# A change to a kernel

A Trainium2 kernel in Tile. Each change is traced through the code before it is run; then its result is given, and at the end why.

## The inputs

From the reference program:

~~~python
D_MODEL = 2048
BATCH = 1
SEQ = 256
DEPTH = 1
DEC_BATCH = 8
DEC_SEQ = 4
PAST_LEN = 2048
PAGE_SIZE = 128
D_RNN = D_MODEL // 2
RNN_BLOCKS = 16
RNN_BW = D_RNN // RNN_BLOCKS
CONV_W = 4
LRU_C = 8.0
D_GMLP = D_MODEL // 2
CHUNK = 128
GMLP_GROUPS = 8
GMLP_GW = D_GMLP // GMLP_GROUPS
D_FF = 5632
ALPHA = (2.0 * DEPTH) ** 0.25
BETA = (8.0 * DEPTH) ** -0.25
LN_EPS = 1e-5
N_MOD = 9
IN_COLS = 2 * D_RNN + 2 * D_GMLP + 2 * D_MODEL
kernel_name = "hybrid_rglru_chunkgmlp_macaron_decode_step"
_drawn_inputs = setup_inputs
def setup_inputs(seed: int = 0) -> dict:
    key = jax.random.key(seed)
    ks = jax.random.split(key, 32)
    f32 = jnp.float32
    L = DEPTH
    def nrm(k, shape, scale):
        return jax.random.normal(k, shape, f32) * scale
    a8 = jax.random.uniform(ks[20], (L, D_RNN), f32, 0.9, 0.999)
    a = a8 ** (1.0 / LRU_C)
    lam = jnp.log(a) - jnp.log1p(-a)
    return {
        'x_prompt': nrm(ks[0], (BATCH, SEQ, D_MODEL), 1.0),
        'x_sample': nrm(ks[1], (DEC_BATCH, DEC_SEQ, D_MODEL), 1.0),
        'state_conv': nrm(ks[2], (L, DEC_BATCH, CONV_W - 1, D_RNN), 1.0),
        'state_h': nrm(ks[3], (L, DEC_BATCH, D_RNN), 0.5),
        'c_prompt': nrm(ks[4], (BATCH, D_MODEL), 1.0),
        'c_sample': nrm(ks[5], (DEC_BATCH, D_MODEL), 1.0),
        'w_ada': nrm(ks[6], (L, D_MODEL, N_MOD * D_MODEL), 0.5 * D_MODEL ** -0.5),
        'b_ada': nrm(ks[7], (L, N_MOD * D_MODEL), 0.02),
        'ffn1_w_gu': nrm(ks[8], (L, D_MODEL, 2 * D_FF), D_MODEL ** -0.5),
        'ffn1_w_down': nrm(ks[9], (L, D_FF, D_MODEL), BETA * D_FF ** -0.5),
        'ffn2_w_gu': nrm(ks[10], (L, D_MODEL, 2 * D_FF), D_MODEL ** -0.5),
        'ffn2_w_down': nrm(ks[11], (L, D_FF, D_MODEL), BETA * D_FF ** -0.5),
        'w_in': nrm(ks[12], (L, D_MODEL, IN_COLS), D_MODEL ** -0.5),
        'conv_w': nrm(ks[13], (L, CONV_W, D_RNN), CONV_W ** -0.5),
        'conv_b': nrm(ks[14], (L, D_RNN), 0.02),
        'lru_wa': nrm(ks[15], (L, RNN_BLOCKS, RNN_BW, RNN_BW), RNN_BW ** -0.5),
        'lru_ba': nrm(ks[16], (L, D_RNN), 0.02),
        'lru_wx': nrm(ks[17], (L, RNN_BLOCKS, RNN_BW, RNN_BW), RNN_BW ** -0.5),
        'lru_bx': nrm(ks[18], (L, D_RNN), 0.02),
        'lru_lambda': lam,
        'gmlp_ln_g': 1.0 + nrm(ks[21], (L, D_GMLP), 0.02),
        'gmlp_ln_b': nrm(ks[22], (L, D_GMLP), 0.02),
        'gmlp_ws': nrm(ks[23], (L, GMLP_GROUPS, CHUNK, CHUNK), CHUNK ** -0.5),
        'gmlp_bs': 1.0 + nrm(ks[24], (L, GMLP_GROUPS, CHUNK), 0.1),
        'w_pa': nrm(ks[25], (L, D_RNN, D_MODEL), D_RNN ** -0.5),
        'w_pb': nrm(ks[26], (L, D_GMLP, D_MODEL), D_GMLP ** -0.5),
        'w_out': nrm(ks[27], (L, D_MODEL, D_MODEL), BETA * D_MODEL ** -0.5),
        'ln_g': 1.0 + nrm(ks[28], (L, 3, D_MODEL), 0.02),
        'ln_b': nrm(ks[29], (L, 3, D_MODEL), 0.02),
    }
def setup_inputs(seed=0):
    import zlib
    import numpy as np
    out = dict(_drawn_inputs(seed))
    spreads = {}
    factors = {'lru_ba': 8.0, 'lru_bx': 7.461, 'gmlp_ln_g': 2.747, 'gmlp_ln_b': 2.827, 'gmlp_bs': 6.547}
    for name, (base, spread) in spreads.items():
        noise = np.random.default_rng([zlib.crc32(name.encode()), seed]).standard_normal(out[name].shape)
        drawn = base * np.exp(spread * noise) if base else spread * noise
        out[name] = __import__('jax').numpy.asarray(drawn.astype(out[name].dtype))
    for name, factor in factors.items():
        out[name] = (out[name] * factor).astype(out[name].dtype)
    return out
~~~

## The kernel

This version passes the check below. Parts that the changes do not touch are left out, as marked.

~~~python
from contextlib import ExitStack
import numpy as np
import concourse.bass as bass
import concourse.tile as tile
from concourse import mybir
from concourse._compat import with_exitstack
from concourse.masks import make_identity
F32 = mybir.dt.float32
F32R = mybir.dt.float32r
AF = mybir.ActivationFunctionType
ALU = mybir.AluOpType
P = 128
D = 2048
KD = D // P
SEQ = 256
DB, DS = 8, 4
NS = DB * DS
T = SEQ + NS
DR = 1024
KR = DR // P
DFF = 5632
JF = DFF // P
JH = JF // 2
CW = 4
G = 8
CH = 128
NC = 1 + DB
NM = 9
CB = 8
ALPHA = 2.0 ** 0.25
EPS = 1e-5
LRU_C = 8.0
XP = SEQ + CW - 1
NXP = XP + DB * (DS + CW - 1)
TTS = ((0, 0, P, 0), (P, P, P, 0), (T - P, SEQ, NS, P - NS))
PLACES = ((0, 320), (16, 320), (8, 320))
UP, UO = 320, 16
TP = 320
KFIRST = 3
def gu_order(first):
    order = []
    if first:
        for f, n in Ada.FIRST:
            order += [(k, a) for j in range(JH) for a in (j, JF + j) for k in range(f, f + n)]
    for half in range(1 if first else 0, 2):
        js = list(range(half * JH, (half + 1) * JH))
        groups = [js[:KFIRST]] + [[j] for j in js[KFIRST:]] if half == 0 else [[j] for j in js]
        for g in groups:
            accs = [a for j in g for a in (j, JF + j)]
            if len(g) > 1:
                order += [(k, a) for k in range(KD) for a in accs]
            else:
                order += [(k, a) for a in accs for k in range(KD)]
    return order
def down_order():
    return [(k, o) for half in range(2) for o in range(KD) for k in range(half * JH, (half + 1) * JH)]
XR, GR, GU, GV, GA, GB = 0, KR, 2 * KR, 3 * KR, 4 * KR, 4 * KR + KD
IN_FIRST = [XR, XR + 1, GV, GV + 1, GV + 2, GV + 3]
def in_order():
    rest = [XR + i for i in range(2, KR)] + [GV + i for i in range(4, KR)] + [GR + i for i in range(KR)]
    rest += [GU + i for i in range(KR)]
    for m in range(KD):
        rest += [GA + m, GB + m]
    return [(k, o) for k in range(KD) for o in IN_FIRST] + [(k, o) for o in rest for k in range(KD)]
def ab_order():
    return [(k, o) for m in range(KD) for o in (m, KD + m) for k in range(KR)]
def out_order():
    return [(k, o) for half in range(2) for o in range(KD) for k in range(half * KR, (half + 1) * KR)]
def relay(w, order):
    k, n = w.shape
    v = w.reshape(k // P, P, n // P, P)
    idx = np.array(order)
    b = v[idx[:, 0], :, idx[:, 1], :]
    return np.ascontiguousarray(b.reshape(-1, CB, P, P).transpose(0, 2, 1, 3).reshape(-1, P, CB * P))
def cols(v):
    v = np.asarray(v)
    return np.ascontiguousarray(v.reshape(v.shape[:-1] + (-1, P)).transpose((v.ndim,) + tuple(range(v.ndim - 1)) + (v.ndim - 1,)))
class Ada:
    FIRST = ((0, 1), (1, 2), (3, 3), (6, 4), (10, 6))
    VECTORS = (2, 3, 4, 5, 6, 7, 8)
    def __init__(self, k):
        self.k = k
        self.pieces, self.vectors = 0, -1
        self.steps = self.run()
    @classmethod
    def groups(cls):
        out = []
        for f, n in cls.FIRST:
            if n < 3:
                out.append([[(0, f, n), (1, f, n)]])
            else:
                w = n if n < 5 else n // 2
                out.append([[(v, f + i, w)] for v in range(2) for i in range(0, n, w)])
        return out + [[[(v, 4 * j, 4)] for j in range(4)] for v in cls.VECTORS]
    @classmethod
    def units(cls, groups):
        ks = 4 // len(groups)
        return [[(i * ks + q, g) for g in range(len(groups)) for q in range(ks)] for i in range(KD // ks)]
    @classmethod
    def layout(cls, w):
        w = w.reshape(KD, P, NM * KD, P)
        out = {}
        for n, groups in enumerate(cls.groups()):
            cut = [np.concatenate([w[:, :, v * KD + t:v * KD + t + m] for v, t, m in g], axis=2) for g in groups]
            units = [np.stack([cut[g][k].reshape(P, -1) for k, g in u], axis=1) for u in cls.units(groups)]
            per = 512 // units[0].shape[2]
            out[f"w_ada{n}"] = np.stack([np.concatenate(units[i:i + per], axis=1) for i in range(0, len(units), per)])
        return out
    def product(self, n, groups):
        k, nc = self.k, self.k.nc
        dram = k.I[f"w_ada{n}"]
        units = self.units(groups)
        width = dram.shape[3]
        per = 512 // width
        ps = k.aux.tile([P, 512], F32, tag="aux", name=f"ada{n}")
        raws, done = {}, 0
        while done < len(units):
            m = min(k.batch if n else 1, len(units) - done)
            for i in range(done, done + m):
                if i % per == 0:
                    raws[i // per] = raw = k.stage(f"wa{n}_{i}", 4 * per, width)
                    for h in range(per):
                        nc.sync.dma_start(raw[:, 4 * h:4 * h + 4, :], dram[i // per][:, 4 * h:4 * h + 4, :])
            if n == 0:
                k.warm((14, 2, 3, 2)[done])
            for q, i in enumerate(reversed(range(done, done + m))):
                for j, (kk, _) in enumerate(units[i]):
                    mm = nc.tensor.matmul(ps[32 * j:32 * j + 32, :width], k.cT[:, kk, :],
                                          raws[i // per][:, 4 * (i % per) + j, :],
                                          start=(done + q == 0), stop=(done + q == len(units) - 1))
                    if k.pin:
                        k.tc.keep_in_program_order(mm)
            done += m
            if done < len(units):
                yield m
        sb = k.tmp.tile([P, 512], F32, tag="adas", name=f"adas{n}", bufs=1)
        nc.scalar.copy(sb[:, :width], ps[:, :width])
        tp = k.aux.tile([P, 4, 4, 32], F32, tag="aux", name=f"adat{n}")
        for c in range(width // P):
            nc.tensor.transpose(tp[:, c, :, :].rearrange("p j n -> p (j n)"), sb[:, c * P:(c + 1) * P], k.ident)
        if n == 0:
            k.warm(4)
        ks = 4 // len(groups)
        if ks == 4:
            (_, t, t1), (_, _, _) = groups[0]
            mod = k.mod01[:, :, t:t + t1, :]
            bias = k.b_ada[:, :2, t:t + t1].unsqueeze(3).to_broadcast([P, 2, t1, NC])
            parts = tp[:, :2 * t1, :, :NC].rearrange("p (v m) q n -> p v m n q", v=2)
            for v in range(2):
                nc.vector.tensor_reduce(mod[:, v], parts[:, v], mybir.AxisListType.X, ALU.add)
            nc.vector.tensor_tensor(mod, mod, bias, ALU.add)
            return m
        for g, parts in enumerate(groups):
            c = 0
            for v, t, t1 in parts:
                mod = k.mods[v][:, t:t + t1, :]
                for q in range(ks):
                    other = mod if q else k.b_ada[:, v, t:t + t1].unsqueeze(2).to_broadcast([P, t1, NC])
                    nc.vector.tensor_tensor(mod, tp[:, c:c + t1, g * ks + q, :NC], other, ALU.add)
                if v in (2, 8):
                    nc.vector.tensor_scalar(mod, mod, 0.5, None, ALU.mult)
                c += t1
        return m
    def run(self):
        for n, groups in enumerate(self.groups()):
            m = yield from self.product(n, groups)
            if n < len(self.FIRST):
                self.pieces += 1
            else:
                self.vectors = self.VECTORS[n - len(self.FIRST)]
            yield m
    def step(self):
        return next(self.steps, 1)
    def until_piece(self, n):
        while self.pieces < n:
            next(self.steps)
    def until(self, v):
        while self.vectors < v:
            next(self.steps)
class Stream:
    def __init__(self, k, name, dram):
        self.k, self.name, self.dram = k, name, dram
        self.i = self.loaded = 0
        self.parts = []
    def split(self, pin_high=False, pin_low=False):
        k, nc, c = self.k, self.k.nc, self.loaded
        self.loaded += 1
        n = f"{self.name}{c}"
        raw = k.wp.tile([P, CB * P], F32, tag="raw", name=f"r_{n}", bufs=4)
        nc.sync.dma_start(raw, self.dram[c])
        wh = k.wp.tile([P, CB * P], F32R, tag="wh", name=f"h_{n}", bufs=3)
        wl = k.wp.tile([P, CB * P], F32R, tag="wl", name=f"l_{n}", bufs=3)
        i = nc.scalar.copy(wh, raw)
        if pin_high:
            k.tc.keep_in_program_order(i)
        self.parts.append((wh, wl))
        def low():
            i = nc.vector.tensor_tensor(wl, raw, wh.bitcast(F32), ALU.subtract)
            if pin_low:
                k.tc.keep_in_program_order(i)
        return low
    def next(self):
        k = self.k
        b = self.i % CB
        if b == 0:
            k.tick()
            if not self.parts:
                with k.tc.high_priority(offset=k.ahead):
                    self.split(k.ahead < 30)()
            self.wh, self.wl = self.parts.pop(0)
        self.i += 1
        s = slice(b * P, (b + 1) * P)
        return self.wh[:, s], self.wl[:, s]
class Kernel:
    def __init__(self, ctx, tc, I, O):
        self.tc, self.nc = tc, tc.nc
        self.I, self.O = I, O
        pool = lambda **kw: ctx.enter_context(tc.tile_pool(**kw))
        self.const = pool(name="const", bufs=1)
        self.wp = pool(name="wp", bufs=2)
        self.act = pool(name="act", bufs=1)
        self.tmp = pool(name="tmp", bufs=2)
        self.mm = pool(name="mm", bufs=6, space=bass.MemoryType.PSUM)
        self.aux = pool(name="aux", bufs=2, space=bass.MemoryType.PSUM)
        self.n = 0
        self.debt, self.rate = 0.0, 0.0
        self.batch = 2
        self.later = []
        self.pin = False
        self.ada = None
        self.ahead = 0
    def tick(self):
        self.debt += self.rate
        while self.debt >= self.batch:
            self.debt -= self.ada.step()
        if self.later:
            f = self.later.pop(0)
            if f:
                f()
    def warm(self, n):
        ps = self.acc()
        for _ in range(n):
            self.tc.keep_in_program_order(self.nc.tensor.matmul(ps[:, :P], self.ones, self.ones, start=True, stop=True))
    def uid(self):
        self.n += 1
        return self.n
    def acc(self):
        return self.mm.tile([P, 512], F32, tag="mm", name=f"mm{self.uid()}")[:, :T]
    def tt(self, dtype=F32):
        return self.act.tile([P, TP], dtype, tag="t", name=f"t{self.uid()}", bufs=48)[:, :T]
    def place(self, stage):
        first, pitch = PLACES[stage]
        self.us2 = self.u[:, first:first + 2 * KD * pitch].rearrange("p (k h t) -> p k h t", h=2, t=pitch)
    def block(self, ps, st, x, first, last):
        nc = self.nc
        wh, wl = st.next()
        nc.tensor.matmul(ps, wh, x[0], start=first, stop=False)
        nc.tensor.matmul(ps, wh, x[1], start=False, stop=False)
        nc.tensor.matmul(ps, wl, x[0], start=False, stop=last)
    def gemm(self, ps, st, xs):
        for k, x in enumerate(xs):
            self.block(ps, st, x, k == 0, k == len(xs) - 1)
    def gemm_k_outer(self, accs, st, xs):
        for k, x in enumerate(xs):
            for ps in accs:
                self.block(ps, st, x, k == 0, k == len(xs) - 1)
    def split(self, x, new):
        nc = self.nc
        hi = new(F32R)
        lo = new(F32R)
        nc.scalar.copy(hi, x)
        nc.vector.tensor_tensor(lo, x, hi.bitcast(F32), ALU.subtract)
        return hi, lo
    @staticmethod
    def smp(ap):
        return ap.rearrange("p (b t) -> p b t", t=DS)
    @staticmethod
    def per(ap, n=DS):
        return ap.unsqueeze(2).to_broadcast([P, DB, n])
    def modulate(self, z, k, scale, shift):
        nc = self.nc
        u = self.tmp.tile([P, T], F32, tag="w", name=f"u32_{self.uid()}", bufs=4)
        us = self.smp(u[:, SEQ:])
        eng = nc.gpsimd if k else nc.vector
        eng.tensor_tensor(us, self.smp(z[:, SEQ:]), self.per(scale[:, k, 1:]), ALU.mult)
        eng.tensor_tensor(us, us, self.per(shift[:, k, 1:]), ALU.add)
        hi, lo = self.us2[:, k, 0, :T], self.us2[:, k, 1, :T]
        if k == 0:
            nc.scalar.activation(hi[:, :SEQ], z[:, :SEQ], AF.Identity, bias=shift[:, k, 0:1], scale=scale[:, k, 0:1])
            nc.scalar.copy(hi[:, SEQ:], u[:, SEQ:])
        nc.vector.tensor_scalar(u[:, :SEQ], z[:, :SEQ], scale[:, k, 0:1], shift[:, k, 0:1], ALU.mult, ALU.add)
        if k:
            nc.scalar.copy(hi, u)
        nc.vector.tensor_tensor(lo, u, hi.bitcast(F32), ALU.subtract)
        return hi, lo
    def normalise(self, which, scale, shift, mean, rstd, nxt):
        self.place(1 + which)
        nc, y, u = self.nc, self.y, self.us2
        wide = lambda a, n: a.unsqueeze(1).to_broadcast([P, n, a.shape[1]])
        def samples(k, n):
            z = y[:, k:k + n, SEQ:]
            if k:
                nc.vector.tensor_tensor(z, z, wide(mean[1][:, SEQ:], n), ALU.subtract)
                nc.vector.tensor_tensor(z, z, wide(rstd[1][:, SEQ:], n), ALU.mult)
            v = self.tmp.tile([P, KD, NS], F32, tag="adas", name=f"us{which}_{k}", bufs=1)[:, :n, :]
            v4, z4 = (a.rearrange("p k (b t) -> p k b t", t=DS) for a in (v, z))
            per = lambda a: a[:, k:k + n, 1:].unsqueeze(3).to_broadcast([P, n, DB, DS])
            nc.vector.tensor_tensor(v4, z4, per(scale), ALU.mult)
            nc.vector.tensor_tensor(v4, v4, per(shift), ALU.add)
            hi, lo = u[:, k:k + n, 0, SEQ:T], u[:, k:k + n, 1, SEQ:T]
            nc.scalar.copy(hi, v)
            nc.vector.tensor_tensor(lo, v, hi.bitcast(F32), ALU.subtract)
        def prompt(k):
            c = T if k == 0 else SEQ
            z = y[:, k, :c]
            nc.vector.tensor_tensor(z, z, mean[k > 0][:, :c], ALU.subtract)
            nc.vector.tensor_tensor(z, z, rstd[k > 0][:, :c], ALU.mult)
            z = y[:, k, :SEQ]
            v = self.tmp.tile([P, T], F32, tag="w", name=f"v{which}_{k}", bufs=4)[:, :SEQ]
            sc, sh = scale[:, k, 0:1], shift[:, k, 0:1]
            hi, lo = u[:, k, 0, :SEQ], u[:, k, 1, :SEQ]
            if k < 2:
                nc.scalar.activation(hi, z, AF.Identity, bias=sh, scale=sc)
                if k == 0:
                    samples(0, 1)
                nc.vector.tensor_scalar(v, z, sc, sh, ALU.mult, ALU.add)
            else:
                nc.scalar.activation(v, z, AF.Identity, bias=sh, scale=sc)
                nc.scalar.copy(hi, v)
            nc.vector.tensor_tensor(lo, v, hi.bitcast(F32), ALU.subtract)
        groups = {0: 1, 1: 3, 4: KD - 4}
        self.later = [None] * KD
        for k in range(KD):
            if k in groups and k:
                samples(k, groups[k])
            prompt(k)
            if k == 0:
                nxt.split(True, True)()
            self.later.append(lambda k=k: self.ln_residual(k, which))
        return [(u[:, k, 0, :T], u[:, k, 1, :T]) for k in range(KD)]
    def residual(self, o, ps, gate):
        nc = self.nc
        y = self.y
        t = self.tmp.tile([P, NS], F32, tag="rs", name=f"rs{self.uid()}", bufs=2)
        nc.vector.tensor_tensor(self.smp(t), self.smp(ps[:, SEQ:]), self.per(gate[:, o, 1:]), ALU.mult)
        nc.vector.scalar_tensor_tensor(y[:, o, :SEQ], ps[:, :SEQ], gate[:, o, 0:1], y[:, o, :SEQ], ALU.mult, ALU.add)
        nc.vector.tensor_tensor(y[:, o, SEQ:], y[:, o, SEQ:], t, ALU.add)
    def ln_begin(self):
        self.sum, self.sq, self.shift = self.tt(), self.tt(), None
    def ln_stats(self, o):
        nc, y = self.nc, self.y
        add = lambda out, a, b: nc.vector.tensor_tensor(out, a, b, ALU.add)
# ... lines 353 to 363 left out
        for t in (range(5) if o == 4 else (o,)):
# ... lines 365 to 370 left out
            q = self.tmp.tile([P, T], F32, tag="w", name=f"q{self.uid()}", bufs=4)
# ... lines 372 to 374 left out
    def ln_end(self):
        nc = self.nc
        keep = self.tc.keep_in_program_order
        self.pin = True
        self.batch = 2
        self.ada.step()
        self.batch = 1
        mom, mean = (self.acc(), self.acc()), self.acc()
        for ps, x in zip(mom, (self.sum, self.sq)):
            for i, (s, _, _, _) in enumerate(TTS):
                keep(nc.tensor.matmul(ps[:, i:i + 1], x[:, s:s + P], self.ones[:, 0:1], start=True, stop=True))
        keep(nc.tensor.matmul(mean, self.ones, self.sum, start=True, stop=True))
        self.ada.step()
        var = self.tmp.tile([P, 3], F32, tag="mv", name=f"mv{self.uid()}", bufs=2)
        sq = self.tmp.tile([P, 3], F32, tag="msq", name=f"msq{self.uid()}", bufs=2)
        nc.scalar.activation(sq, mom[0][:, :3], AF.Square)
        nc.vector.tensor_tensor(sq, mom[1][:, :3], sq, ALU.subtract)
        nc.vector.tensor_scalar(sq, sq, 0.0, EPS, ALU.max, ALU.add)
        nc.gpsimd.tensor_tensor(var, sq, self.mhalf[:, :3], ALU.pow)
        ps = self.acc()
        for i, (_, d, n, s) in enumerate(TTS):
            keep(nc.tensor.matmul(ps[:, d:d + n], var[:, i:i + 1].to_broadcast([P, P]), self.ident[:, s:s + n],
                                  start=True, stop=True))
        out = []
        for x in (mean, ps):
            sb = self.tmp.tile([P, T], F32, tag="w", name=f"ln{self.uid()}", bufs=4)
            nc.scalar.copy(sb, x)
            out.append((x, sb))
        self.ada.step()
        self.pin, self.batch = False, 4
        return out
    def inv_std(self, mv):
        nc = self.nc
        nc.vector.tensor_scalar(mv[:, :, 1], mv[:, :, 1], EPS, None, ALU.add)
        nc.gpsimd.tensor_tensor(mv[:, :, 1], mv[:, :, 1], self.mhalf[:, :mv.shape[1]], ALU.pow)
    def ln_mod(self, which, sh, sc):
        nc = self.nc
        scale = self.tmp.tile([P, KD, NC], F32, tag="lsc", name=f"lsc{which}", bufs=1)
        shift = self.tmp.tile([P, KD, NC], F32, tag="lsh", name=f"lsh{which}", bufs=1)
        wide = lambda a: a.unsqueeze(2).to_broadcast([P, KD, NC])
        nc.vector.tensor_tensor(scale, self.mods[sc], wide(self.ln_g[:, which, :]), ALU.mult)
        nc.vector.tensor_tensor(shift, self.mods[sc], wide(self.ln_b[:, which, :]), ALU.mult)
        nc.vector.tensor_tensor(shift, shift, self.mods[sh], ALU.add)
        return scale, shift
    def ln_residual(self, o, which):
        i = self.nc.scalar.activation(self.y[:, o, :], self.y[:, o, :], AF.Identity,
                                      bias=self.ln_ab[:, which, o:o + 1], scale=self.ln_ag[:, which, o:o + 1])
        self.tc.keep_in_program_order(i)
    def ffn(self, name, us, gate, after=None):
        nc = self.nc
        gu, dn = self.streams[f"{name}_gu"], self.streams[f"{name}_down"]
        def glu(g, v):
            s = self.tmp.tile([P, T], F32, tag="w", name=f"silu{self.uid()}", bufs=4)
            nc.scalar.activation(s, g, AF.Silu)
            nc.vector.tensor_tensor(s, s, v, ALU.mult)
            return self.split(s, self.tt)
        for half in range(2):
            hs = []
            n = JH
            if half == 1 and name == "f1":
                self.decay()
            if half == 0 and us is None:
                hs = self.first_half(gu, glu)
                us = self.us
                n = 0
            elif half == 0:
                self.batch = 4
                accs = [self.acc() for _ in range(2 * KFIRST)]
                self.gemm_k_outer(accs, gu, us)
                for j in range(KFIRST):
                    hs.append(glu(accs[2 * j], accs[2 * j + 1]))
                n -= KFIRST
            for _ in range(n):
                g = self.acc()
                self.gemm(g, gu, us)
                v = self.acc()
                self.gemm(v, gu, us)
                hs.append(glu(g, v))
            if half == 1:
                self.ln_begin()
            else:
                self.ada.until(8 if name == "f2" else 2)
            for o in range(KD):
                ps = self.acc()
                self.gemm(ps, dn, hs)
                if half == 1 and after and o == KD - 1:
                    with self.tc.high_priority(offset=self.ahead):
                        after.split()()
                        after.split()()
                self.residual(o, ps, gate)
                if half == 1:
                    self.ln_stats(o)
    def first_half(self, gu, glu):
        nc = self.nc
        self.us, hs = [], []
        part = {}
        pieces = Ada.FIRST
        for c, (f, n) in enumerate(pieces):
            self.ada.until_piece(c + 1)
            low = gu.split(True, True) if c == 0 else None
            for k in range(f, f + n):
                self.us.append(self.modulate(self.y[:, k, :], k, self.mods[1], self.mods[0]))
            if low:
                low()
            if c + 1 < len(pieces):
                steps = len(Ada.units(Ada.groups()[c + 1]))
                self.rate = steps / (0.8 * JH * 2 * n / CB)
            else:
                self.rate = 0.22
                self.batch = 4
            for j in range(JH):
                done = []
                for q in range(2):
                    ps = self.acc()
                    self.gemm(ps, gu, self.us[f:f + n])
                    if c == 0:
                        part[j, q] = self.tt()
                        if q == 0:
                            nc.scalar.copy(part[j, q], ps)
                        else:
                            nc.vector.tensor_copy(part[j, q], ps)
                    else:
                        nc.vector.tensor_tensor(part[j, q], part[j, q], ps, ALU.add)
                self.ahead = min(400, self.ahead + 5)
                if j == 1 and c + 1 < len(pieces):
                    f1, n1 = pieces[c + 1]
                    self.tc.keep_in_program_order(nc.sync.dma_start(self.y[:, f1:f1 + n1, :], self.I["x"][:, f1:f1 + n1, :]))
                if c + 1 == len(pieces):
                    hs.append(glu(part[j, 0], part[j, 1]))
        for k in range(KD):
            self.tc.keep_in_program_order(nc.scalar.mul(self.y[:, k, :], self.y[:, k, :], ALPHA))
        self.load_params()
        return hs
    def load_consts(self):
        nc, c, I = self.nc, self.const, self.I
        self.ident = c.tile([P, P], F32, name="ident")
        make_identity(nc, self.ident)
        self.ones = c.tile([P, P], F32, name="ones")
        nc.gpsimd.memset(self.ones, 1.0 / D)
        self.mhalf = c.tile([P, 4], F32, name="mhalf")
        nc.gpsimd.memset(self.mhalf, -0.5)
        self.cT = c.tile([P, KD, 32], F32, name="cT")
        nc.gpsimd.memset(self.cT, 0.0)
        cc = self.tt()[:, :KD * NC].rearrange("p (k n) -> p k n", n=NC)
        nc.sync.dma_start(cc, I["c"])
        nc.scalar.activation(self.cT[:, :, :NC], cc, AF.Silu)
        self.y = self.act.tile([P, KD, T], F32, name="y")
        self.u = self.act.tile([P, 2 * KD * UP + UO], F32R, name="u")
        self.place(0)
        n = Ada.FIRST[0][1]
        nc.scalar.dma_start(self.y[:, :n, :], I["x"][:, :n, :])
        self.b_ada = c.tile([P, NM, KD], F32, name="b_ada")
        nc.scalar.dma_start(self.b_ada, I["b_ada"])
        for v in (1, 4, 7):
            nc.vector.tensor_scalar(self.b_ada[:, v, :], self.b_ada[:, v, :], 1.0, None, ALU.add)
        self.mod01 = c.tile([P, 2, KD, NC], F32, name="mod01")
        self.mods = [self.mod01[:, 0], self.mod01[:, 1]] + [c.tile([P, KD, NC], F32, name=f"mod{v}") for v in range(2, NM)]
    def load_params(self):
        nc, c, I = self.nc, self.const, self.I
        keep = self.tc.keep_in_program_order
        self.ln_g = c.tile([P, 3, KD], F32, name="ln_g")
        keep(nc.gpsimd.dma_start(self.ln_g, I["ln_g"]))
        self.ln_b = c.tile([P, 3, KD], F32, name="ln_b")
        keep(nc.gpsimd.dma_start(self.ln_b, I["ln_b"]))
        self.ln_ag = c.tile([P, 2, KD], F32, name="ln_ag")
        self.ln_ab = c.tile([P, 2, KD], F32, name="ln_ab")
        nc.vector.tensor_scalar(self.ln_ag, self.ln_g[:, :2, :], ALPHA, None, ALU.mult)
        nc.vector.tensor_scalar(self.ln_ab, self.ln_b[:, :2, :], ALPHA, None, ALU.mult)
        self.rp = c.tile([P, 8, KR], F32, name="rp")
        keep(nc.gpsimd.dma_start(self.rp, I["rp"]))
        self.stc = c.tile([P, KR, DB, CW - 1], F32, name="stc")
        keep(nc.gpsimd.dma_start(self.stc, I["state_conv"]))
        self.sth = c.tile([P, KR, DB], F32, name="sth")
        keep(nc.gpsimd.dma_start(self.sth, I["state_h"]))
        self.ncv = c.tile([P, KR, NC, CW - 1], F32, name="ncv")
        self.nh = c.tile([P, KR, NC], F32, name="nh")
    def decay(self):
        nc, c = self.nc, self.const
        lam = self.rp[:, 7, :]
        t = [c.tile([P, KR], F32, name=f"sp{i}") for i in range(4)]
# ... lines 555 to 569 left out
        self.ls = c.tile([P, KR], F32, name="ls")
        self.nls = c.tile([P, KR], F32, name="nls")
        nc.vector.tensor_scalar(self.ls, p, -LRU_C, None, ALU.mult)
        nc.vector.tensor_scalar(self.nls, p, LRU_C, None, ALU.mult)
    def conv(self, i, ps):
        nc = self.nc
        xp = self.tmp.tile([P, NXP], F32, tag="xp", name=f"xp{i}", bufs=2)
        xs = xp[:, XP:].rearrange("p (b t) -> p b t", b=DB)
        nc.gpsimd.memset(xp[:, :CW - 1], 0.0)
        nc.gpsimd.tensor_copy(xs[:, :, :CW - 1], self.stc[:, i])
        nc.scalar.copy(xp[:, CW - 1:XP], ps[:, :SEQ])
        nc.scalar.copy(xs[:, :, CW - 1:], self.smp(ps[:, SEQ:]))
        nc.gpsimd.tensor_copy(self.ncv[:, i, 0, :], xp[:, SEQ:XP])
        nc.gpsimd.tensor_copy(self.ncv[:, i, 1:, :], xs[:, :, DS:])
        xc = self.tt()
        for dst, src in ((xc[:, :SEQ], lambda k: xp[:, k:k + SEQ]), (self.smp(xc[:, SEQ:]), lambda k: xs[:, :, k:k + DS])):
            w = lambda k: self.rp[:, k, i:i + 1]
            nc.vector.tensor_scalar(dst, src(0), w(0), self.rp[:, 4, i:i + 1], ALU.mult, ALU.add)
            for k in range(1, CW):
                nc.vector.scalar_tensor_tensor(dst, src(k), w(k), dst, ALU.mult, ALU.add)
        return xc
    def gates(self, i, xc):
        nc = self.nc
        out = []
        for w, b in ((self.wa, 5), (self.wx, 6)):
            ps = self.aux.tile([P, 512], F32, tag="aux", name=f"gate{self.uid()}")[:, :T]
            mm = nc.tensor.matmul(ps, w[:, i * P:(i + 1) * P], xc, start=True, stop=True)
            self.tc.keep_in_program_order(mm)
            s = self.tt()
            nc.scalar.activation(s, ps, AF.Sigmoid, bias=self.rp[:, b, i:i + 1])
            out.append(s)
        return out
    def lru(self, xcs, rs, igs):
        nc = self.nc
        ths, sqs = [], []
        for i in range(KR):
            th, sq = self.tt(), self.tmp.tile([P, T], F32, tag="w", name=f"sq{i}", bufs=4)
            nc.scalar.activation(th, rs[i], AF.Tanh, scale=self.nls[:, i:i + 1])
            nc.scalar.activation(rs[i], rs[i], AF.Exp, scale=self.ls[:, i:i + 1])
            nc.scalar.activation(sq, rs[i], AF.Square)
            nc.vector.scalar_tensor_tensor(th, sq, 1.0, th, ALU.add, ALU.mult)
            ths.append(th)
        for i in range(KR):
            nc.scalar.activation(ths[i], ths[i], AF.Sqrt)
            nc.gpsimd.memset(ths[i][:, 0:1], 1.0)
        for i in range(KR):
            a, b, m = rs[i], igs[i], ths[i]
            nc.gpsimd.tensor_tensor(b, b, xcs[i], ALU.mult)
            nc.vector.tensor_tensor(b, b, m, ALU.mult)
            a0 = self.smp(a[:, SEQ:])[:, :, 0]
            b0 = self.smp(b[:, SEQ:])[:, :, 0]
            t = self.tmp.tile([P, DB], F32, tag="h0", name=f"h0_{i}", bufs=2)
            nc.gpsimd.tensor_tensor(t, a0, self.sth[:, i], ALU.mult)
            nc.gpsimd.memset(a0, 0.0)
            nc.vector.tensor_tensor(b0, b0, t, ALU.add)
            nc.vector.tensor_tensor_scan(m, a, b, 0.0, ALU.mult, ALU.add)
            nc.gpsimd.tensor_copy(self.nh[:, i, 0:1], m[:, SEQ - 1:SEQ])
            nc.gpsimd.tensor_copy(self.nh[:, i, 1:], self.smp(m[:, SEQ:])[:, :, DS - 1])
        return ths
    def stage(self, name, n, width):
        return self.wp.tile([P, n, width], F32, tag="stage", name=name, bufs=4)
    def pair(self, name):
        t = self.stage(name, 2, 1024)
        return t[:, 0, :], t[:, 1, :]
    def gmlp(self, gvs, out):
        nc, I = self.nc, self.I
        gam, bet = self.pair("gambet")
        nc.sync.dma_start(gam, I["gmlp_g"].partition_broadcast(P))
        nc.sync.dma_start(bet, I["gmlp_b"].partition_broadcast(P))
        wst, bst = self.pair("wstbst")
        nc.sync.dma_start(wst, I["ws"])
        w3 = wst.rearrange("p (g t) -> p g t", g=G)
        nc.gpsimd.affine_select(w3, w3, [[0, G], [1, CH]], ALU.is_ge, 0.0, base=0, channel_multiplier=-1)
        nc.sync.dma_start(bst, I["bs"].partition_broadcast(P))
        b3 = bst.rearrange("p (g t) -> p g t", g=G)
        wss = self.const.tile([P, G, NS], F32, name="wss")
        self.tc.keep_in_program_order(nc.scalar.dma_start(wss, I["ws_s"]))
        nc.gpsimd.affine_select(wss, wss, [[0, G], [1, NS]], ALU.is_ge, 0.0, base=P - NS, channel_multiplier=-1)
        for i, (src, dst, n, first) in enumerate(TTS):
            v = self.act.tile([P, DR], F32, tag="vtok", name=f"vtok{i}", bufs=1)
            st = self.tmp.tile([P, 1, 2, 6], F32, tag="gst", name=f"gst{i}", bufs=2)
            for h in range(2):
                tp = self.aux.tile([P, 4, P], F32, tag="aux", name=f"gvt{i}_{h}")
                for q in range(4):
                    nc.tensor.transpose(tp[:, q, :], gvs[4 * h + q][:, src:src + P], self.ident)
                nc.scalar.copy(v[:, 512 * h:512 * h + 512], tp.rearrange("p a b -> p (a b)"))
                nc.vector.bn_stats(st[:, 0, h, :], v[:, 512 * h:512 * h + 512])
            mv = self.tmp.tile([P, 1, 2], F32, tag="gmv", name=f"gmv{i}", bufs=2)
# ... lines 658 to 662 left out
            if i == 2:
                nc.sync.dma_start(self.O["new_v"], v[first:first + n, :])
            yield
            for h in range(2):
                ps = self.aux.tile([P, 4, P], F32, tag="aux", name=f"gsp{i}_{h}")
                for q in range(4):
                    g = 4 * h + q
                    w = w3[:, g, :] if i < 2 else wss[:, g, :]
                    mm = nc.tensor.matmul(ps[:, q, :n], v[:, g * P:(g + 1) * P], w, start=True, stop=True)
                    if g == 0:
                        self.tc.keep_in_program_order(mm)
                for q in range(4):
                    g = 4 * h + q
                    if i < 2:
                        nc.vector.tensor_tensor(out[g][:, dst:dst + n], ps[:, q, :], b3[:, g, :], ALU.add)
                    else:
                        nc.vector.tensor_tensor(self.smp(out[g][:, dst:dst + n]), self.smp(ps[:, q, :n]),
                                                b3[:, g, :DS].unsqueeze(1).to_broadcast([P, DB, DS]), ALU.add)
    def mixing(self, us, gate, after):
        nc, I = self.nc, self.I
        win, wab, wo = (self.streams[n] for n in ("w_in", "w_ab", "w_out"))
        self.wa, self.wx = self.pair("wawx")
        nc.sync.dma_start(self.wa, I["lru_wa"])
        nc.sync.dma_start(self.wx, I["lru_wx"])
        xcs, rs, igs = [], [], []
        gvs, As, Bs = [], [], []
        hs = sm = steps = None
        waiting = []
        self.batch = 2
        T0 = 11
        def xr(i, ps):
            xcs.append(self.conv(i, ps))
        def rgate(i):
            r, g = self.gates(i, xcs[i])
            rs.append(r), igs.append(g)
        def gv(i, ps):
            gvs.append(self.tt())
            nc.scalar.copy(gvs[i], ps)
        def gr(i, ps):
            s = self.tmp.tile([P, T], F32, tag="w", name=f"gelu{i}", bufs=4)
            nc.scalar.activation(s, ps, AF.Gelu_apprx_tanh)
            nc.vector.tensor_tensor(s, s, hs[i], ALU.mult)
            As.append(self.split(s, self.tt))
        def gu(i, ps):
            nc.vector.tensor_tensor(sm[i], sm[i], ps, ALU.mult)
            Bs.append(self.split(sm[i], self.tt))
        accs = [self.acc() for _ in IN_FIRST]
        self.gemm_k_outer(accs, win, us)
        for i in range(4):
            gv(i, accs[2 + i])
        for i in range(2):
            xr(i, accs[i])
        for n, (f, i) in enumerate([(xr, i) for i in range(2, KR)] + [(gv, i) for i in range(4, KR)]
                                   + [(f, i) for f in (gr, gu) for i in range(KR)]):
            ps = self.acc()
            self.gemm(ps, win, us)
            waiting.append((f, i, ps))
            if n == T0:
                sm = [self.tt() for _ in range(G)]
                steps = self.gmlp(gvs, sm)
            if n >= T0 and (n - T0) % 3 == 0:
                next(steps, None)
            if f != gu or n >= T0 + 9:
                for g, j, p in waiting:
                    g(j, p)
                waiting = []
            if n < KR:
                rgate(n)
            if n == KR - 1:
                hs = self.lru(xcs, rs, igs)
                nc.sync.dma_start(self.O["new_conv"], self.ncv)
                nc.sync.dma_start(self.O["new_h"], self.nh)
        self.batch = 4
        for half in range(2):
            ms = []
            for _ in range(KR):
                sg = []
                for q in range(2):
                    ps = self.acc()
                    self.gemm(ps, win, us)
                    s = self.tmp.tile([P, T], F32, tag="w", name=f"sg{self.uid()}", bufs=4)
                    nc.scalar.activation(s, ps, AF.Sigmoid)
                    sg.append(s)
                for q, xs in enumerate((As, Bs)):
                    ps = self.acc()
                    self.gemm(ps, wab, xs)
                    nc.vector.tensor_tensor(sg[q], sg[q], ps, ALU.mult)
                nc.vector.tensor_tensor(sg[0], sg[0], sg[1], ALU.add)
                ms.append(self.split(sg[0], self.tt))
            if half == 1:
                self.ln_begin()
            for o in range(KD):
                ps = self.acc()
                self.gemm(ps, wo, ms)
                if half == 1 and o == KD - 1:
                    with self.tc.high_priority(offset=self.ahead):
                        after.split()()
                        after.split()()
                self.residual(o, ps, gate)
                if half == 1:
                    self.ln_stats(o)
    def run(self):
        nc = self.nc
        self.load_consts()
        self.ada = Ada(self)
        self.streams = {n: Stream(self, n, self.I[n]) for n in ("f1_gu", "f1_down", "w_in", "w_ab", "w_out", "f2_gu", "f2_down")}
        m = self.mods
        self.ffn("f1", None, m[2], self.streams["w_in"])
        self.ada.until(4)
        for which in range(2):
            scale, shift = self.ln_mod(which, *((3, 4), (6, 7))[which])
            mean, rstd = self.ln_end()
            us = self.normalise(which, scale, shift, mean, rstd, self.streams[("w_in", "f2_gu")[which]])
            if which == 0:
                self.mixing(us, m[5], self.streams["f2_gu"])
                self.ada.until(7)
            else:
                self.ffn("f2", us, m[8])
        mean, rstd = self.ln_end()
        y = self.y
        sizes = (1, 1, 2, 2, 2, 2, 2, 1)
        pieces = [(sum(sizes[:i]), n) for i, n in enumerate(sizes)]
        wide = lambda x, n: x.unsqueeze(1).to_broadcast([P, n, T])
        affine = lambda i: dict(scale=self.ln_g[:, 2, i:i + 1], bias=self.ln_b[:, 2, i:i + 1])
        def centre(k, n):
            nc.vector.tensor_tensor(y[:, k:k + n, :], y[:, k:k + n, :], wide(mean[0], n), ALU.subtract)
        for p in pieces[:3]:
            centre(*p)
        last = sum(sizes)
        for i, (k, n) in enumerate(pieces):
            z = y[:, k:k + n, :]
            nc.vector.tensor_tensor(z, z, wide(rstd[0], n), ALU.mult)
            for t in range(k, k + n):
                nc.scalar.activation(y[:, t, :], y[:, t, :], AF.Identity, **affine(t))
            nc.sync.dma_start(self.O["y"][:, k:k + n, :], z)
            if i + 3 < len(pieces):
                centre(*pieces[i + 3])
            if i % 2 == 1 and last < KD:
                z = y[:, last, :]
                nc.gpsimd.tensor_tensor(z, z, mean[1], ALU.subtract)
                nc.gpsimd.tensor_tensor(z, z, rstd[1], ALU.mult)
                nc.gpsimd.tensor_scalar(z, z, self.ln_g[:, 2, last:last + 1], self.ln_b[:, 2, last:last + 1], ALU.mult, ALU.add)
                nc.sync.dma_start(self.O["y"][:, last, :], z)
                last += 1
@with_exitstack
def trunk_kernel(ctx: ExitStack, tc: tile.TileContext, I, O):
    Kernel(ctx, tc, I, O).run()
OUTS = {
# ... lines 811 to 815 left out
def layout(x):
    x = {k: np.asarray(v) for k, v in x.items()}
    f = np.float32
    A = {}
# ... lines 820 to 866 left out
def kernel(**inputs):
    import concourse.bacc as bacc
    from concourse.bass_utils import run_bass_kernel_spmd
    arrays = layout(inputs)
    nc = bacc.Bacc("TRN2", target_bir_lowering=False, num_devices=1, dynamic_dma_scratch_size=4096)
    I = {n: nc.dram_tensor(f"in_{n}_dram", a.shape, F32, kind="ExternalInput").ap() for n, a in arrays.items()}
    O = {n: nc.dram_tensor(f"out_{n}_dram", s, F32, kind="ExternalOutput").ap() for n, s in OUTS.items()}
    with tile.TileContext(nc) as tc:
        trunk_kernel(tc, I, O)
    r = run_bass_kernel_spmd(nc, [{f"in_{n}_dram": a for n, a in arrays.items()}], core_ids=[0])
    return unlay({n: r.results[0][f"out_{n}_dram"] for n in OUTS})
~~~

## The check

Each version is built for the chip and then run in the instruction-level simulator with its race detector on. The run must end, and the outputs must be finite and agree with the reference within bounds. A version can fail by a data race, a semaphore race, a deadlock, NaN or inf, wrong values, a read of memory that it has not written, or a refusal by the build. The simulator fills memory that was never written with NaN and refuses most reads of bytes that still belong to an earlier tile. Tile gives a tile its slot at its first write; tiles of one tag take their slots in the order in which the code first writes them, while other ready work may be reordered; a deadlock over slots is found when the kernel is built.

## Change 1, to the kernel above

~~~diff
--- before.py
+++ after.py
@@ -7,6 +7,7 @@
 from concourse.masks import make_identity
 F32 = mybir.dt.float32
 F32R = mybir.dt.float32r
+BF16 = mybir.dt.bfloat16
 AF = mybir.ActivationFunctionType
 ALU = mybir.AluOpType
 P = 128
@@ -33,8 +34,8 @@
 XP = SEQ + CW - 1
 NXP = XP + DB * (DS + CW - 1)
 TTS = ((0, 0, P, 0), (P, P, P, 0), (T - P, SEQ, NS, P - NS))
-PLACES = ((0, 320), (16, 320), (8, 320))
-UP, UO = 320, 16
+PLACES = ((0, 320), (0, 320), (0, 320))
+UP, UO = 320, 0
 TP = 320
 KFIRST = 3
 def gu_order(first):
@@ -81,6 +82,7 @@
     def __init__(self, k):
         self.k = k
         self.pieces, self.vectors = 0, -1
+        self.mid = False
         self.steps = self.run()
     @classmethod
     def groups(cls):
@@ -106,6 +108,19 @@
             per = 512 // units[0].shape[2]
             out[f"w_ada{n}"] = np.stack([np.concatenate(units[i:i + per], axis=1) for i in range(0, len(units), per)])
         return out
+    def split(self, name, dram, parts):
+        k, nc = self.k, self.k.nc
+        w1, w2, w3 = parts
+        with k.tc.high_priority(offset=k.ahead):
+            raw = k.wp.tile([P, CB * P], F32, tag="raw", name=name, bufs=4).rearrange("p (a b) -> p a b", a=2)
+            nc.sync.dma_start(raw, dram)
+            nc.scalar.copy(w1, raw)
+            nc.vector.tensor_tensor(raw, raw, w1, ALU.subtract)
+            nc.scalar.copy(w2, raw)
+            nc.vector.tensor_tensor(w3, raw, w2, ALU.subtract)
+    def finish(self):
+        while self.mid:
+            next(self.steps)
     def product(self, n, groups):
         k, nc = self.k, self.k.nc
         dram = k.I[f"w_ada{n}"]
@@ -116,6 +131,25 @@
         raws, done = {}, 0
         while done < len(units):
             m = min(k.batch if n else 1, len(units) - done)
+            halves = n >= len(self.FIRST) and not k.pin
+            if halves:
+                parts = [k.stage(f"w{p}_{n}_{done}", 8, width, BF16) for p in range(3)]
+                for q in range(m):
+                    for h in (0, 2):
+                        self.split(f"wa{n}_{done + q}_{h}", dram[done + q][:, h:h + 2, :],
+                                   [w[:, 4 * q + h:4 * q + h + 2, :] for w in parts])
+                        self.mid = (q, h) != (m - 1, 2)
+                        if self.mid:
+                            yield 0.5
+                for q in range(m):
+                    for p, w in enumerate(parts):
+                        for j, (kk, _) in enumerate(units[done + q]):
+                            nc.tensor.matmul(ps[32 * j:32 * j + 32, :width], k.cs[:, kk, :], w[:, 4 * q + j, :],
+                                             start=(done + q + p == 0), stop=(p == 2 and done + q == len(units) - 1))
+                done += m
+                if done < len(units):
+                    yield 0.5
+                continue
             for i in range(done, done + m):
                 if i % per == 0:
                     raws[i // per] = raw = k.stage(f"wa{n}_{i}", 4 * per, width)
@@ -157,10 +191,13 @@
                 for q in range(ks):
                     other = mod if q else k.b_ada[:, v, t:t + t1].unsqueeze(2).to_broadcast([P, t1, NC])
                     nc.vector.tensor_tensor(mod, tp[:, c:c + t1, g * ks + q, :NC], other, ALU.add)
+                    if n >= len(self.FIRST):
+                        for r in (NC, 2 * NC):
+                            nc.vector.tensor_tensor(mod, tp[:, c:c + t1, g * ks + q, r:r + NC], mod, ALU.add)
                 if v in (2, 8):
                     nc.vector.tensor_scalar(mod, mod, 0.5, None, ALU.mult)
                 c += t1
-        return m
+        return 0.5 if halves else m
     def run(self):
         for n, groups in enumerate(self.groups()):
             m = yield from self.product(n, groups)
@@ -231,7 +268,7 @@
         self.ahead = 0
     def tick(self):
         self.debt += self.rate
-        while self.debt >= self.batch:
+        while self.debt >= (0.5 if self.ada.pieces == len(Ada.FIRST) else self.batch):
             self.debt -= self.ada.step()
         if self.later:
             f = self.later.pop(0)
@@ -401,7 +438,7 @@
             nc.scalar.copy(sb, x)
             out.append((x, sb))
         self.ada.step()
-        self.pin, self.batch = False, 4
+        self.pin, self.batch = False, 2
         return out
     def inv_std(self, mv):
         nc = self.nc
@@ -438,7 +475,7 @@
                 us = self.us
                 n = 0
             elif half == 0:
-                self.batch = 4
+                self.batch = 2
                 accs = [self.acc() for _ in range(2 * KFIRST)]
                 self.gemm_k_outer(accs, gu, us)
                 for j in range(KFIRST):
@@ -455,6 +492,9 @@
             else:
                 self.ada.until(8 if name == "f2" else 2)
             for o in range(KD):
+                if half == 1 and o == KD - 4:
+                    self.ada.finish()
+                    self.rate = 0.0
                 ps = self.acc()
                 self.gemm(ps, dn, hs)
                 if half == 1 and after and o == KD - 1:
@@ -480,8 +520,9 @@
                 steps = len(Ada.units(Ada.groups()[c + 1]))
                 self.rate = steps / (0.8 * JH * 2 * n / CB)
             else:
-                self.rate = 0.22
-                self.batch = 4
+                self.split_c()
+                self.rate = 0.26
+                self.batch = 2
             for j in range(JH):
                 done = []
                 for q in range(2):
@@ -505,6 +546,15 @@
             self.tc.keep_in_program_order(nc.scalar.mul(self.y[:, k, :], self.y[:, k, :], ALPHA))
         self.load_params()
         return hs
+    def split_c(self):
+        nc, cs = self.nc, self.cs
+        rest = self.tt()[:, :KD * NC].rearrange("p (k n) -> p k n", n=NC)
+        c = self.cT[:, :, :NC]
+        nc.gpsimd.memset(cs, 0.0)
+        nc.scalar.copy(cs[:, :, :NC], c)
+        nc.vector.tensor_tensor(rest, c, cs[:, :, :NC], ALU.subtract)
+        nc.scalar.copy(cs[:, :, NC:2 * NC], rest)
+        nc.vector.tensor_tensor(cs[:, :, 2 * NC:3 * NC], rest, cs[:, :, NC:2 * NC], ALU.subtract)
     def load_consts(self):
         nc, c, I = self.nc, self.const, self.I
         self.ident = c.tile([P, P], F32, name="ident")
@@ -518,6 +568,7 @@
         cc = self.tt()[:, :KD * NC].rearrange("p (k n) -> p k n", n=NC)
         nc.sync.dma_start(cc, I["c"])
         nc.scalar.activation(self.cT[:, :, :NC], cc, AF.Silu)
+        self.cs = c.tile([P, KD, 32], BF16, name="cs")
         self.y = self.act.tile([P, KD, T], F32, name="y")
         self.u = self.act.tile([P, 2 * KD * UP + UO], F32R, name="u")
         self.place(0)
@@ -626,8 +677,8 @@
             nc.gpsimd.tensor_copy(self.nh[:, i, 0:1], m[:, SEQ - 1:SEQ])
             nc.gpsimd.tensor_copy(self.nh[:, i, 1:], self.smp(m[:, SEQ:])[:, :, DS - 1])
         return ths
-    def stage(self, name, n, width):
-        return self.wp.tile([P, n, width], F32, tag="stage", name=name, bufs=4)
+    def stage(self, name, n, width, dtype=F32):
+        return self.wp.tile([P, n, width], dtype, tag="stage", name=name, bufs=4)
     def pair(self, name):
         t = self.stage(name, 2, 1024)
         return t[:, 0, :], t[:, 1, :]
@@ -688,7 +739,7 @@
         gvs, As, Bs = [], [], []
         hs = sm = steps = None
         waiting = []
-        self.batch = 2
+        self.rate = 0.0
         T0 = 11
         def xr(i, ps):
             xcs.append(self.conv(i, ps))
@@ -732,7 +783,7 @@
                 hs = self.lru(xcs, rs, igs)
                 nc.sync.dma_start(self.O["new_conv"], self.ncv)
                 nc.sync.dma_start(self.O["new_h"], self.nh)
-        self.batch = 4
+        self.rate = 0.36
         for half in range(2):
             ms = []
             for _ in range(KR):
@@ -751,7 +802,12 @@
                 ms.append(self.split(sg[0], self.tt))
             if half == 1:
                 self.ln_begin()
+            else:
+                self.ada.until(5)
             for o in range(KD):
+                if half == 1 and o == KD - 6:
+                    self.ada.finish()
+                    self.rate = 0.0
                 ps = self.acc()
                 self.gemm(ps, wo, ms)
                 if half == 1 and o == KD - 1:
@@ -775,6 +831,7 @@
             us = self.normalise(which, scale, shift, mean, rstd, self.streams[("w_in", "f2_gu")[which]])
             if which == 0:
                 self.mixing(us, m[5], self.streams["f2_gu"])
+                self.rate = 0.22
                 self.ada.until(7)
             else:
                 self.ffn("f2", us, m[8])
~~~

### Trace

1. The hunks, in order.
- `BF16` is added. `PLACES` becomes three equal entries and `UO` becomes 0.
- `Ada.mid`, `Ada.split` (tag "raw", 4 bufs) and `finish` are added.
- `product` gets a `halves` branch: three bf16 tiles of tag "stage", matmuls from `k.cs` into the aux bank `ps`, and yields of 0.5. Two extra adds over columns `NC` and `2*NC` follow, with a new return value.
- `tick` gets a threshold of 0.5 once `pieces == 5`.
- `batch` is 2 in `ln_end` and `ffn`. `finish` and `rate = 0` are added late in `ffn` and `mixing`.
- `first_half` calls `split_c`, with rate 0.26 and batch 2. `split_c` writes `cs`.
- `load_consts` declares `cs` [128,16,32] bf16.
- `stage` takes a dtype. `mixing` changes its rates and adds `until(5)`. `run` sets rate 0.22.

2. `PLACES` and `UO`. `place` takes `2*KD*pitch = 2*16*320 = 10240` elements from 0. The tile holds `2*KD*UP + 0 = 10240`, so the view ends exactly at the tile's end. The later `normalise` now overwrites the same bytes that earlier matmuls read. Those are tracked tile accesses, the earlier gemms come first in program order, and none of them needs the new values. This costs waits only.

3. Shapes in `halves`. For n >= 5 there are four groups, so `ks = 1`, there are 16 units and width is 512. `dram[i]` is [128,4,512]. `raw` has 1024 fp32, viewed as [128,2,512], which matches `dram[..][:, h:h+2, :]`. Each part has 8*512*2 = 8192 bytes; the old stage tile had 4*512*4 = 8192. With m = 2 the rows are `4*q+h` up to 7, inside 8. Does `batch` ever exceed 2? Every remaining assignment is 1 or 2, so no.

4. Accumulation flags. `start=(done + q + p == 0)` is true for the first product of each j, and each j writes its own 32-partition quadrant of `ps`. The Trainium skill's PSUM page gives the clearing as bank by quadrant, so the four starts do not disturb each other. `stop` is set at p = 2 of unit 15. The output is [32,512] fp32, one bank. The operands are bf16 on both sides, both in SBUF.

5. Mixing the branches in one product. In `ln_end`, `pin` is true and the old path multiplies by `cT`, whose columns 9 to 31 are zero. Those matmuls add the complete product to columns 0 to 8 and zero to 9 to 26, so the sum of the three column groups stays right. Could a pinned step resume inside a half-done pair? `finish` runs at `KD - 4` or `KD - 6` and the rate is then 0, so `mid` stays False. That holds up.

6. Precision. w is split in three bf16 parts and c in three parts placed in columns 0-8, 9-17 and 18-26, which is 27 of 32. All nine cross products are summed by the adds at `r` in (9, 18). The arithmetic is sound if `cs` holds its values.

7. Who writes `cs`, and when is it first read? It is declared in `load_consts` with no write. The only writer is `split_c`, called in `first_half` in the `else` of `c + 1 < len(pieces)`, that is at c = 4. The reader is the matmul with `k.cs[:, kk, :]`, under `n >= len(self.FIRST) and not k.pin`. Question: can the generator enter n = 5 before c = 4? `until_piece` only forces progress; nothing holds the generator back after piece 5. The debt has to be run by hand.

8. Ticks come at stream indices divisible by 8, with 44*n blocks per piece.
- c = 0: blocks 0..43, 6 ticks. Rate = 4/(0.8*5.5) = 0.909, debt 5.45. Batch is the constructor's 2, so two steps of 2 bring product 1 to its end (`pieces = 2`). Left: 1.45.
- c = 1: blocks 44..131, 11 ticks. Product 2 has 8 units, rate 8/8.8 = 0.909, debt 1.45+10.0 = 11.45. Five steps: four finish product 2 (`pieces = 3`) and one enters product 3. Left: 1.45.
- c = 2: blocks 132..263, 16 ticks. Product 3 has 8 units, rate 8/13.2 = 0.606, debt 1.45+9.70 = 11.15. Five steps: three finish product 3 (`pieces = 4`) and two enter product 4, so 4 of its 16 units are done. Left: 1.15.
- c = 3: blocks 264..439, 22 ticks. Rate 16/17.6 = 0.909. Product 4 needs six more steps, 12 of debt. At the 12th tick the debt reached is 1.15+10.91 = 12.06, so `pieces` becomes 5 there, with 0.06 left.

9. Ten ticks of c = 3 remain, and the threshold is now 0.5. They bring 9.09 of debt, about 18 steps of 0.5. The first step enters product 5: `k.pin` is False, so `halves` is True; it allocates the three parts, does split (0,0) and yields. Steps two and three do (0,2) and (1,0). The fourth does (1,2), sets `mid` False, and issues the 24 matmuls that read `k.cs` for units 0 and 1. That is reached at about the third tick after piece 5, still inside c = 3. Roughly eight units are multiplied this way before c = 4 begins.

10. Does anything else fill `cs` first? `load_consts` writes `cT`, not `cs`, and its memset goes to `cT`. The memset of `cs` is inside `split_c`. So the matmuls name a tile with no earlier write in program order; Tile orders the later write after these reads, not before them. The old code ran ahead in the same way, but it read `cT`, which was filled at the start.

11. Remaining places. `split_c` takes one more tag "t" tile for `rest`, at a time when 44 `part` tiles of 48 bufs are held; `cc` was released long before, so it fits. The SBUF growth is 1024 bytes for `cs` less 64 for `u`; the total cannot be formed from the printed parts. Ada's raw tiles are consumed at once by their copy and subtraction, so the four "raw" slots turn over. The stage tag has 4 slots: three parts at once plus a pair; in `mixing` the rate is 0 while the two gmlp pairs and `wawx` are held.

12. Weighing. Shapes, banks, flags and split arithmetic hold. The early entry into product 5 is fixed by program-time counting, so it occurs on every schedule: `cs` is read before `split_c` has written it. The forecast is a refusal over a read of never-written memory. If it slipped through, NaN would spread into `mods[2]`, but the read is met first.

Verdict before the run: it reads memory that it has not written, or goes out of bounds (chance of passing: 4 in 100).

### Result

The version read memory that it had not written, or went out of bounds.

~~~text
RuntimeError: Attempt to read data for sbuf tensor cs_87 (id: 11) accessed memory that's uninitialized
~~~

## Trying a fix

Steps 7 to 10 of the trace found this. The message's `cs_87` is the tile named `cs`, read through `k.cs[:, kk, :]` before `split_c` writes it at c = 4. `split_c` must precede every product that reads `cs`; calling it in `load_consts`, just after `cT` is filled, holds whatever the debt count is.

~~~diff
--- before.py
+++ after.py
@@ -521,5 +521,4 @@
                 self.rate = steps / (0.8 * JH * 2 * n / CB)
             else:
-                self.split_c()
                 self.rate = 0.26
                 self.batch = 2
@@ -570,4 +569,5 @@
         nc.scalar.activation(self.cT[:, :, :NC], cc, AF.Silu)
         self.cs = c.tile([P, KD, 32], BF16, name="cs")
+        self.split_c()
         self.y = self.act.tile([P, KD, T], F32, name="y")
         self.u = self.act.tile([P, 2 * KD * UP + UO], F32R, name="u")
~~~

All 32 columns of `cs` are now zeroed and the 27 used ones filled before the generator exists, so every product from 5 on has an earlier write. `rest` takes a second "t" tile before any `part` tile, well inside 48 slots, and no space is added. The remaining risk is a fault hidden behind this one: a slot deadlock among the "raw" and "stage" tiles, or a switch between pinned and split steps. Both look sound, so passing is likely. Chance of passing: 83 in 100.

The patched version passed the check.

The pass confirms that the missing earlier write was the fault, and bears out the forecast that no deadlock or pinned-step fault lay behind it; the patched version was not run on a chip. The patch cures the fault. It gives up only the late place: the small split now stands before `y` is loaded in program order. A call at the start of the c = 3 pass, ahead of its ticks, would also precede the first read.

## Why change 1 failed

The rule that bytes must be written before they are read comes from the message and the check; and, as in step 10 of the trace, Tile orders a read only after writes that stand before it in the program. In the original kernel the generator ran ahead in the same way without harm, because its matmuls read `cT`, filled in `load_consts`. A chip would be harmed too by the failing version's own order: whatever SBUF held would be multiplied into `ps` and reach `mods[2]`, with nothing to redo it. The wrong values on a chip are not run.

The trace in hindsight. The forecast was right, and for the real cause. Steps 7 to 9 decided it: step 7 asked who writes `cs`, and steps 8 and 9 ran the debt by hand. Recounted, their ticks, remainders and eight early units hold. The patched version, which differs from the failing one only in where `split_c` is called, settles for the simulator the doubts closed in steps 2 to 6 and 11: the new placement, accumulation flags, mixed pinned steps, precision, and slots or space. No step rested on a left-out line; step 11 left the space total open.

To carry over. When a change gives a generator driven by a debt counter a new operand that is filled at a fixed point of another loop, run the counter by hand to see whether the generator reaches its first read before that point.
